# A change to a kernel

A Trainium2 kernel in Tile for eight cores. Each change is traced through the code before it is run; then its result is given, and at the end why.

## The inputs

From the reference program:

~~~python
D_MODEL = 1024
BATCH = 1
SEQ = 4096
DEPTH = 1
HEAD_DIM = 64
ATTN_WIDTH = D_MODEL // 2
N_ATTN_HEADS = ATTN_WIDTH // HEAD_DIM
SG_WIDTH = D_MODEL // 2
SG_GROUP_DIM = 64
N_SG_GROUPS = SG_WIDTH // SG_GROUP_DIM
SG_CHUNK = 128
MEM_WIDTH = D_MODEL // 2
N_MEM_HEADS = 4
MEM_HEAD_DIM = MEM_WIDTH // N_MEM_HEADS
N_MEM = 256
D_MIX = ATTN_WIDTH + SG_WIDTH + MEM_WIDTH
IN_WIDTHS = (ATTN_WIDTH, ATTN_WIDTH, ATTN_WIDTH, ATTN_WIDTH,
             2 * SG_WIDTH, SG_WIDTH,
             MEM_WIDTH, MEM_WIDTH)
IN_WIDTH = sum(IN_WIDTHS)
DILATED_CONFIGS = ((128, 1), (512, 4), (2048, 16))
BAND_BLOCK = 64
N_REL_BUCKETS = 32
REL_MAX_DISTANCE = 1024
EPS = 1e-6
NEG_BIG = -1e30
kernel_name = "hybrid_dilated_sgu_memory_layer"
_first_inputs = setup_float32
_narrow_inputs = setup_float32
~~~

The reference program's inputs, by name, type and shape, before any split over the cores:

~~~text
x: bfloat16 [1, 4096, 1024]
mem: bfloat16 [1, 256, 1024]
norm_g: bfloat16 [1, 1024]
mem_norm_g: bfloat16 [1, 1024]
w_in: bfloat16 [1, 1024, 4608]
sg_ln_g: bfloat16 [1, 512]
sg_ln_b: bfloat16 [1, 512]
sg_w: bfloat16 [1, 8, 128, 128]
sg_b: bfloat16 [1, 8, 128]
w_mem_kv: bfloat16 [1, 1024, 1024]
w_out: bfloat16 [1, 1536, 1024]
rel_bias: bfloat16 [32, 8]
final_norm_g: bfloat16 [1024]
~~~

## The kernel

This version passes the check below.

~~~python
import math
from contextlib import ExitStack
import ml_dtypes
import numpy as np
import concourse.bass as bass
from concourse import mybir
from concourse.libnrt import PhysicalAddress, get_dma_mask_from_physical, logical_to_physical_core_id
F32 = mybir.dt.float32
BF = mybir.dt.bfloat16
ACT = mybir.ActivationFunctionType
ALU = mybir.AluOpType
AX = mybir.AxisListType
BIG = 1.0e30
BRK, LATE = -1.0, -2.0
GROUPS = [list(range(8))]
CFG = ((1, 1, 32), (4, 4, 8), (16, 16, 2))
def input_shard_spec():
    all8 = ("core_a", "core_b", "hbm")
    return {"rel_bias": (None, all8), "w_mem_kv": (None, None, all8)}
def _bucket(rel):
    half, max_exact = 16, 8
    ret = (rel > 0).astype(np.int32) * half
    n = np.abs(rel)
    large = max_exact + (np.log(np.maximum(n, 1).astype(np.float32) / max_exact)
                         / math.log(1024 / max_exact) * (half - max_exact)).astype(np.int32)
    large = np.minimum(large, half - 1)
    return (ret + np.where(n < max_exact, n, large)).astype(np.int32)
def _onehot():
    oh = np.zeros((32, 3 * 129), np.float32)
    rel = np.arange(129) - 64
    for c, (d, _, _) in enumerate(CFG):
        b = _bucket(rel * d)
        oh[b, c * 129 + np.arange(129)] = 1.0
    return oh
def kernel(tc, ins, outs):
    ET = mybir.EngineType
    with tc.manual_schedule(engines={ET.PE, ET.DVE, ET.Activation, ET.SP, ET.Pool}):
        _body(tc, ins, outs)
def send_rows(tc, cc, ogs, ob, sems):
    w = 1024 // len(ogs)
    for arm in tc.SwitchCoreId([mybir.EngineType.Pool], n=512):
        phys, masks, r = _peers(arm)
        dst = PhysicalAddress.from_phys(phys(0))
        for h, og in enumerate(ogs):
            if r == 0:
                continue
            cc.remote_dma(og[:, r, :], ob[:, w * h:w * h + w], remote_sem=sems[h], pid=dst.pnc,
                          routing_id=arm.pa.rid, dma_engine_mask=masks[r])
def wait_rows(tc, cc, ogs, sems):
    for h, og in enumerate(ogs):
        for arm in tc.SwitchCoreId([mybir.EngineType.Pool], n=512):
            phys, masks, r = _peers(arm)
            if r == 0:
                cc.wait_inc(sems[h], sum(bin(m).count("1") for m in masks[1:]), acquire=[og])
def _peers(arm):
    base = arm.logical - arm.logical % 8
    def phys(r):
        return logical_to_physical_core_id(base + r, arm.node_id_4, trn_type="TRN2")
    return phys, [get_dma_mask_from_physical(phys(r), phys(0)) for r in range(8)], arm.logical % 8
def _body(tc, ins, outs):
    nc = tc.nc
    x, mem, w_in = ins["x"], ins["mem"], ins["w_in"]
    out = outs[0]
    with ExitStack() as st:
        E = st.enter_context
        cst = E(tc.tile_pool(name="cst", bufs=1))
        wp = E(tc.tile_pool(name="wp", bufs=5))
        wop = E(tc.tile_pool(name="wop", bufs=3))
        wk = E(tc.tile_pool(name="wk", bufs=2))
        w1 = E(tc.tile_pool(name="w1", bufs=1))
        wk3 = E(tc.tile_pool(name="wk3", bufs=2))
        wk4 = E(tc.tile_pool(name="wk4", bufs=4))
        pj = E(tc.tile_pool(name="pj", bufs=2, space=bass.MemoryType.PSUM))
        ps = E(tc.tile_pool(name="ps", bufs=3, space=bass.MemoryType.PSUM))
        wk8 = E(tc.tile_pool(name="wk8", bufs=7))
        pt = E(tc.tile_pool(name="pt", bufs=2, space=bass.MemoryType.PSUM))
        po = E(tc.tile_pool(name="po", bufs=1, space=bass.MemoryType.PSUM))
        dr = E(tc.tile_pool(name="dr", bufs=1, space=bass.MemoryType.DRAM))
        eye = nc.inline_tensor(np.eye(128, dtype=np.float32).astype(ml_dtypes.bfloat16))
        oh_d = nc.inline_tensor(_onehot().astype(ml_dtypes.bfloat16))
        ident = cst.tile([128, 128], BF, name="ident")
        nc.scalar.dma_start(out=ident[:], in_=eye[:])
        gT = cst.tile([128, 8], BF, name="gT")
        nc.scalar.dma_start(out=gT[:], in_=ins["norm_g"][0].rearrange("(k p) -> p k", p=128))
        gF = cst.tile([128, 8], F32, name="gF")
        nc.vector.tensor_copy(gF[:], gT[:])
        oh = w1.tile([32, 387], BF, name="z")
        nc.scalar.dma_start(out=oh[:], in_=oh_d[:])
        rb = cst.tile([32, 1], BF, name="rb")
        nc.scalar.dma_start(out=rb[:], in_=ins["rel_bias"][:, :])
        mhalf = cst.tile([128, 4], F32, name="mhalf")
        nc.gpsimd.memset(mhalf[:], -0.5)
        pid = nc.sync.partition_id()
        xt = []
        for t in range(4):
            xx = cst.tile([128, 1024], BF, name=f"x{t}")
            nc.sync.dma_start(out=xx[:], in_=x[0, bass.ds(pid * 128 + 1024 * t, 128), :])
            xt.append(xx)
        def wload(c0):
            w = wp.tile([128, 8, 512], BF, name="w")
            nc.sync.dma_start(out=w[:], in_=w_in[0, :, c0:c0 + 512].rearrange("(k p) n -> p k n", p=128))
            return w
        wq = wload(0)
        wk_ = wload(512)
        wv = wload(1024)
        bB1 = wp.tile([128, 4096], BF, name="w")
        sv = bB1[:, 0:2048].rearrange("p (s t e) -> p s t e", s=8, t=4)
        memx = bB1[:, 2048:4096].rearrange("p (m d) -> p m d", m=2)
        sq = wop.tile([64, 8, 512], BF, name="wo")
        sk = wop.tile([64, 8, 512], BF, name="wo")
        bB2 = wop.tile([128, 4096], BF, name="wo")
        hmT = bB2[:, 0:2048].rearrange("p (k m) -> p k m", k=8)
        wm = bB2[:, 2048:3072].rearrange("p (k n) -> p k n", k=8)
        sgw = bB2[:, 3072:4096].rearrange("p (g q) -> p g q", g=8)
        mgT = cst.tile([128, 8], BF, name="mgT")
        nc.sync.dma_start(out=mgT[:], in_=ins["mem_norm_g"][0].rearrange("(k p) -> p k", p=128))
        nc.sync.dma_start(out=memx, in_=mem[0].rearrange("(m p) d -> p m d", p=128))
        nc.sync.dma_start(out=wm, in_=ins["w_mem_kv"][0].rearrange("(k p) n -> p k n", p=128))
        nc.sync.dma_start(out=sgw, in_=ins["sg_w"][0].rearrange("g p q -> p g q"))
        wvv = wload(2560)
        sgb = cst.tile([128, 8], BF, name="sgb")
        nc.sync.dma_start(out=sgb[:], in_=ins["sg_b"][0].rearrange("g p -> p g"))
        lng = cst.tile([128, 512], BF, name="lng")
        lnb = cst.tile([128, 512], BF, name="lnb")
        nc.sync.dma_start(out=lng[:], in_=ins["sg_ln_g"][0:1, :].to_broadcast([128, 512]))
        nc.sync.dma_start(out=lnb[:], in_=ins["sg_ln_b"][0:1, :].to_broadcast([128, 512]))
        def rstd_of(ssq, n, scale, name):
            v = wk.tile([128, n], F32, name=name + "v")
            nc.vector.tensor_scalar(v[:], ssq, scale, 1e-6, ALU.mult, ALU.add)
            r = wk.tile([128, n], F32, name=name + "r")
            nc.gpsimd.tensor_tensor(r[:], v[:], mhalf[:, 0:n], ALU.pow)
            return r
        hT = cst.tile([128, 8, 512], BF, name="hT")
        xr = []
        ssqs = []
        for t in range(4):
            junk = w1.tile([128, 1024], BF, name="junk")
            ssq = wk4.tile([128, 1], F32, name="ssq")
            nc.scalar.activation(junk[:], xt[t][:], ACT.Square, accum_out=ssq[:])
            ssqs.append(ssq)
        def x_rstd(t):
            v = wk4.tile([128, 1], F32, name="xrv")
            nc.vector.tensor_scalar(v[:], ssqs[t][:], 1.0 / 1024, 1e-6, ALU.mult, ALU.add)
            r = wk4.tile([128, 1], F32, name="xrr")
            nc.gpsimd.tensor_tensor(r[:], v[:], mhalf[:, 0:1], ALU.pow)
            xr.append(r)
        tps = {}
        def x_scale(t):
            xs = wk.tile([128, 1024], BF, name="xs")
            nc.vector.tensor_scalar(xs[:], xt[t][:], xr[t][:], None, ALU.mult)
            tp = pt.tile([128, 8, 128], BF, name="pt")
            for k in range(8):
                nc.tensor.transpose(tp[:, k, :], xs[:, 128 * k:128 * k + 128], ident[:])
            tps[t] = tp
        def x_out(t):
            kd = (8, 6, 5, 4)[t]
            nc.vector.tensor_tensor(hT[:, 0:kd, 128 * t:128 * t + 128], tps[t][:, 0:kd, :],
                                    gT[:, 0:kd].unsqueeze(2).to_broadcast([128, kd, 128]), ALU.mult)
            for k in range(kd, 8):
                nc.scalar.mul(hT[:, k, 128 * t:128 * t + 128], tps[t][:, k, :], gF[:, k:k + 1])
        rbB = wk.tile([32, 128], BF, name="at")
        nc.vector.memset(rbB[:], -1.0)
        gy = cst.tile([128, 8, 512], BF, name="gy")
        vt = gy[:].rearrange("p a b -> p (a b)").bitcast(F32)[:, 0:1152].rearrange("p (c t) -> p c t", c=3)
        nc.gpsimd.memset(vt, BIG)
        V1 = cst.tile([128, 33, 1, 65], BF, name="V1")
        V4 = cst.tile([128, 9, 4, 65], BF, name="V4")
        V16 = cst.tile([128, 3, 16, 65], BF, name="V16")
        Vs = (V1, V4, V16)
        vm = cst.tile([128, 2, 4, 129], BF, name="vm")
        pL = [cst.tile([128, 4, 256], BF, name=f"pL{i}") for i in range(2)]
        def pool_init():
            for V in Vs:
                nc.gpsimd.memset(V[:, :, :, 64:65], 2.0)
                nc.gpsimd.memset(V[0:64, 0, :, 0:64], 0.0)
            for V, m in ((V1, 32), (V4, 8), (V16, 2)):
                nc.gpsimd.memset(V[64:128, m, :, :], 0.0)
            nc.gpsimd.memset(vm[:, :, :, 128:129], 2.0)
            for p in pL:
                nc.gpsimd.memset(p[:, :, 0:64], 0.0)
        x_rstd(0)
        x_rstd(1)
        x_scale(0)
        x_rstd(2)
        x_scale(1)
        x_out(0)
        x_rstd(3)
        x_scale(2)
        x_out(1)
        x_scale(3)
        x_out(2)
        x_out(3)
        pool_init()
        nc.vector.tensor_scalar(rbB[:], rbB[:], rb[:], None, ALU.mult)
        acc = ps.tile([128, 512], F32, name="S")
        nc.tensor.matmul(acc[:, 0:387], rbB[:], oh[:], start=True, stop=True)
        nc.vector.tensor_copy(vt[:, :, 0:129], acc[:, 0:387].rearrange("p (c t) -> p c t", c=3))
        vtd = dr.tile([128 * 1152], F32, name="vtd")
        nc.sync.dma_start(out=vtd[:].rearrange("(p f) -> p f", p=128), in_=vt.rearrange("p c t -> p (c t)"))
        Bt = cst.tile([128, 3, 256], F32, name="Bt")
        for c in range(3):
            a = vtd[384 * c:384 * c + 127 * 1151 + 256]
            src = bass.AP(tensor=a.tensor, offset=a.offset, ap=[[1151, 128], [1, 256]])
            nc.sync.dma_start(out=Bt[:, c, :], in_=src)
        QK2 = cst.tile([128, 2, 4, 8, 128], BF, name="QKT")
        nc.gpsimd.memset(QK2[64:128], 0.0)
        QKT = QK2[0:64]
        V_d = dr.tile([4096, 64], BF, name="V_d")
        mssq = wk.tile([128, 2], F32, name="mssq")
        mxs = {}
        def m_scale(m):
            xs = wk.tile([128, 1024], BF, name="xs")
            nc.vector.tensor_scalar(xs[:], memx[:, m, :], mr[:, m:m + 1], None, ALU.mult)
            mxs[m] = xs
        def m_out(m):
            tp = pt.tile([128, 8, 128], BF, name="pt")
            for k in range(8):
                nc.tensor.transpose(tp[:, k, :], mxs[m][:, 128 * k:128 * k + 128], ident[:])
            nc.vector.tensor_tensor(hmT[:, :, 128 * m:128 * m + 128], tp[:],
                                    mgT[:].unsqueeze(2).to_broadcast([128, 8, 128]), ALU.mult)
        sgT = bB1[:, 2048:3072].rearrange("p (g q) -> p g q", g=8)
        for a, w in ((0, wq), (1, wk_)):
            for b in range(4):
                if a == 1 and b == 0:
                    for m in range(2):
                        junk = w1.tile([128, 1024], BF, name="junk")
                        nc.scalar.activation(junk[:], memx[:, m, :], ACT.Square, accum_out=mssq[:, m:m + 1])
                    mr = rstd_of(mssq[:], 2, 1.0 / 1024, "mr")
                if a == 1 and 1 <= b <= 2:
                    m_scale(b - 1)
                if a == 1 and b >= 2:
                    m_out(b - 2)
                acc = pj.tile([128, 512], F32, name="pj")
                for k in range(8):
                    nc.tensor.matmul(acc[:], w[:, k, 128 * b:128 * b + 128], hT[:, k, :], start=(k == 0), stop=(k == 7))
                sc = -0.125 if a == 0 else 1.0
                nc.scalar.mul((sq, sk)[a][:, 2 * b, :], acc[0:64, :], sc)
                nc.vector.tensor_scalar((sq, sk)[a][:, 2 * b + 1, :], acc[64:128, :], sc, None, ALU.mult)
        with tc.collective(replica_groups=GROUPS, shared_outs=[QKT], sems=1) as cc:
            inc = 0
            for a, src in ((0, sq), (1, sk)):
                inc += cc.remote_dma_broadcast_einops(
                    QKT[:, a], src[:].rearrange("e s (t i) -> e s t i", t=4),
                    remote_sem=cc.sems[0], rearrange="R e S t i -> S e t R i")
            cc.wait_inc(cc.sems[0], inc, acquire=[QKT])
        QTf = QK2[:, 0].rearrange("e t r i -> e (t r i)")
        KTf = QK2[:, 1].rearrange("e t r i -> e (t r i)")
        for t in range(4):
            acc = pj.tile([128, 512], F32, name="pj")
            for k in range(8):
                nc.tensor.matmul(acc[:], hT[:, k, 128 * t:128 * t + 128], wv[:, k, :], start=(k == 0), stop=(k == 7))
            if t == 1:
                tp = pt.tile([128, 8, 128], BF, name="pt")
                for g in range(8):
                    nc.tensor.transpose(tp[:, g, :], sgw[:, g, :], ident[:])
                nc.vector.tensor_copy(sgT, tp[:])
            eng = nc.scalar.copy if t % 2 else nc.vector.tensor_copy
            eng(sv[:, :, t, :], acc[:].rearrange("p (s e) -> p s e", s=8))
        with tc.collective(replica_groups=GROUPS, shared_outs=[V_d[:]], sems=1) as cc:
            inc = cc.remote_dma_broadcast_einops(
                V_d[:].rearrange("(t r p) e -> t r p e", t=4, r=8), sv,
                remote_sem=cc.sems[0], rearrange="R p S t e -> S t R p e")
            cc.wait_inc(cc.sems[0], inc, acquire=[V_d[:]])
        warm = wk.tile([128, 4], F32, name="mmt")
        nc.scalar.activation(warm[:], mhalf[:], ACT.Gelu_apprx_tanh)
        acc = pj.tile([128, 512], F32, name="pj")
        for k in range(8):
            nc.tensor.matmul(acc[:, 0:256], wm[:, k, :], hmT[:, k, :], start=(k == 0), stop=(k == 7))
        kvs = wk.tile([128, 256], BF, name="at")
        nc.scalar.copy(kvs[:], acc[:, 0:256])
        kvT = cst.tile([128, 8, 256], BF, name="kvT")
        with tc.collective(replica_groups=GROUPS, shared_outs=[kvT[:]], sems=1) as cc:
            inc = cc.remote_dma_broadcast_einops(kvT[:], kvs[:], remote_sem=cc.sems[0], repeat="R p m -> S p R m")
            cc.wait_inc(cc.sems[0], inc, acquire=[kvT[:]])
        def proj_half(w, t, acc, half):
            for k in range(4 * half, 4 * half + 4):
                nc.tensor.matmul(acc[:], hT[:, k, 128 * t:128 * t + 128], w[:, k, :], start=(k == 0), stop=(k == 7))
        def proj(w, t):
            acc = ps.tile([128, 512], F32, name="S")
            proj_half(w, t, acc, 0)
            proj_half(w, t, acc, 1)
            return acc
        ya = [cst.tile([128, 8, 64], BF, name=f"ya{t}") for t in range(4)]
        ym = [gy[:, t, :] for t in range(4)]
        ys = [cst.tile([128, 512], BF, name=f"ys{t}") for t in range(4)]
        ga = [gy[:, 4 + t, :] for t in range(4)]
        wu = wload(2048)
        def mixing(t, vh, u):
            acc = pj.tile([128, 512], F32, name="pj")
            for g in range(8):
                nc.tensor.matmul(acc[:, 64 * g:64 * g + 64], sgT[:, g, :], vh[:, 64 * g:64 * g + 64], start=True, stop=True)
            mx = wk.tile([128, 8, 64], F32, name="tf")
            nc.vector.tensor_tensor(mx[:], acc[:].rearrange("p (g e) -> p g e", g=8), sgb[:].unsqueeze(2).to_broadcast([128, 8, 64]), ALU.add)
            nc.vector.scalar_tensor_tensor(ys[t][:], mx[:].rearrange("p g e -> p (g e)"), 0.5, u[:], ALU.mult, ALU.mult)
        def vv_unit(t):
            vv = wk.tile([128, 512], BF, name="yg")
            nc.scalar.activation(vv[:], proj(wvv, t)[:], ACT.Gelu_apprx_tanh)
            bs = wk.tile([128, 6], F32, name="bs")
            nc.vector.bn_stats(bs[:], vv[:])
            mv = wk.tile([128, 2], F32, name="mv")
            nc.vector.bn_aggr(mv[:], bs[:])
            r = rstd_of(mv[:, 1:2], 1, 1.0, "lr")
            vh = wk.tile([128, 512], BF, name="mpT")
            nc.vector.tensor_scalar(vh[:], vv[:], mv[:, 0:1], r[:], ALU.subtract, ALU.mult)
            nc.vector.tensor_tensor(vh[:], vh[:], lng[:], ALU.mult)
            nc.vector.tensor_tensor(vh[:], vh[:], lnb[:], ALU.add)
            return vh
        def u_unit(t):
            u = wk.tile([128, 512], BF, name="mp")
            nc.scalar.activation(u[:], proj(wu, t)[:], ACT.Gelu_apprx_tanh)
            return u
        vh0 = vv_unit(0)
        vh1 = vv_unit(1)
        wqm = wload(3584)
        wgm = wload(4096)
        for q, (m, p0) in enumerate(((0, 64), (1, 0), (1, 64), (2, 0))):
            nc.sync.dma_start(out=V16[p0:p0 + 64, m, :, 0:64], in_=V_d[1024 * q:1024 * q + 1024].rearrange("(p r) e -> p r e", r=16))
        v4 = V_d[:].rearrange("(m h p r) e -> h r p m e", m=8, h=2, r=4)
        for r4 in range(4):
            nc.sync.dma_start(out=V4[64:128, 0:8, r4, 0:64], in_=v4[0, r4])
            nc.sync.dma_start(out=V4[0:64, 1:9, r4, 0:64], in_=v4[1, r4])
        v1 = V_d[:].rearrange("(m h p) e -> h p m e", h=2, p=64)
        nc.sync.dma_start(out=V1[64:128, 0:32, 0, 0:64], in_=v1[0])
        nc.sync.dma_start(out=V1[0:64, 1:33, 0, 0:64], in_=v1[1])
        u0 = u_unit(0)
        vh2 = vv_unit(2)
        mixing(0, vh0, u0)
        u1 = u_unit(1)
        mixing(1, vh1, u1)
        vh3 = vv_unit(3)
        u2 = u_unit(2)
        mixing(2, vh2, u2)
        u3 = u_unit(3)
        qmT = cst.tile([128, 4, 512], BF, name="qmT")
        def gate_unit(w, t, dst, mul=False):
            acc = pj.tile([128, 512], F32, name="pj")
            proj_half(w, t, acc, 0)
            yield 1.05
            proj_half(w, t, acc, 1)
            th = wk.tile([128, 512], F32, name="tf")
            nc.scalar.activation(th[:], acc[:], ACT.Tanh, scale=0.5)
            yield 1.05
            if mul:
                gb = wk.tile([128, 512], BF, name="yg")
                nc.vector.scalar_tensor_tensor(gb[:], th[:], 1.0, acc[:], ALU.add, ALU.mult)
                nc.gpsimd.tensor_tensor(dst[:], gb[:], dst[:], ALU.mult)
                gated.add(id(dst))
            else:
                nc.vector.scalar_tensor_tensor(dst[:], th[:], 1.0, acc[:], ALU.add, ALU.mult)
            gated.add(id(dst))
        gated = set()
        def qm_unit(h):
            acc = pj.tile([128, 512], F32, name="pj")
            for k in range(8):
                nc.tensor.matmul(acc[:], wqm[:, k, 128 * h:128 * h + 128], hT[:, k, :], start=(k == 0), stop=(k == 7))
                if k == 3:
                    yield 1.05
            nc.scalar.mul(qmT[:, h, :], acc[:], -(128.0 ** -0.5))
            yield 1.05
        def mem_kv_unit():
            tp = pt.tile([128, 8, 128], BF, name="pt")
            for h in range(4):
                for m in range(2):
                    nc.tensor.transpose(tp[:, 4 * m + h, :], kvT[:, 4 + h, 128 * m:128 * m + 128], ident[:])
            for m in range(2):
                nc.vector.tensor_copy(vm[:, m, :, 0:128], tp[:, 4 * m:4 * m + 4, :])
            yield 0.6
        mem_p, mem_pT = {}, {}
        def mem_S(u):
            t, h2 = u // 2, u % 2
            S = ps.tile([128, 2, 256], F32, name="S")
            for hh in range(2):
                h = 2 * h2 + hh
                nc.tensor.matmul(S[:, hh, :], qmT[:, h, 128 * t:128 * t + 128], kvT[:, h, :], start=True, stop=True)
            mt = wk.tile([128, 4], F32, name="mmt")
            nc.vector.tensor_reduce(mt[:, 0:2], S[:], AX.X, ALU.min)
            p = wk.tile([128, 2, 256], BF, name="mp")
            for hh in range(2):
                nc.scalar.activation(p[:, hh, :], S[:, hh, :], ACT.Exp, bias=mt[:, hh:hh + 1], scale=-1.0)
            mem_p[u] = p
        def mem_T(u):
            p = mem_p.pop(u)
            T = pt.tile([128, 4, 128], BF, name="pt")
            for hh in range(2):
                for m in range(2):
                    nc.tensor.transpose(T[:, 2 * hh + m, :], p[:, hh, 128 * m:128 * m + 128], ident[:])
            pT = wk.tile([128, 4, 128], BF, name="mpT")
            nc.scalar.copy(pT[:], T[:])
            mem_pT[u] = pT
        def mem_O(u):
            t, h2 = u // 2, u % 2
            pT = mem_pT.pop(u)
            o = po.tile([128, 2, 129], F32, name="o")
            for hh in range(2):
                h = 2 * h2 + hh
                for m in range(2):
                    nc.tensor.matmul(o[:, hh, :], pT[:, 2 * hh + m, :], vm[:, m, h, :], start=(m == 0), stop=(m == 1))
            assert id(ym[t]) in gated
            mem_done.add(u)
            rl = wk.tile([128, 2], F32, name="rl")
            nc.vector.reciprocal(rl[:], o[:, :, 128])
            for hh in range(2):
                h = 2 * h2 + hh
                sl = ym[t][:, 128 * h:128 * h + 128]
                nc.vector.scalar_tensor_tensor(sl, o[:, hh, 0:128], rl[:, hh:hh + 1], sl, ALU.mult, ALU.mult)
        wo = []
        def wo_load(k3):
            w = wop.tile([128, 4, 1024], BF, name="wo")
            nc.sync.dma_start(out=w[:], in_=ins["w_out"][0, 512 * k3:512 * k3 + 512, :].rearrange("(k p) n -> p k n", p=128))
            wo.append(w)
        def filler():
            mixing(3, vh3, u3)
            yield 0.3
            wgs = wload(3072)
            wga = wload(1536)
            for k3 in range(3):
                wo_load(k3)
            units = [qm_unit(0), mem_kv_unit(), qm_unit(1), qm_unit(2), qm_unit(3)]
            gs = [gate_unit(wgs, t, ys[t], mul=True) for t in range(4)]
            gm = [gate_unit(wgm, t, ym[t]) for t in range(4)]
            gg = [gate_unit(wga, t, ga[t]) for t in range(4)]
            units += [gm[0], gs[0], gg[0], gm[1], gs[1], gm[2], gm[3], gg[1], gs[2], gg[2], gs[3], gg[3]]
            for unit in units:
                active[0] = True
                yield from unit
                active[0] = False
                yield 0.0
        active = [False]
        mem_done = set()
        def ready(t):
            return (merged.get(t, 99) <= now[0] - 2 and 2 * t + 1 in mem_done
                    and id(ga[t]) in gated and id(ys[t]) in gated)
        def out_full(t):
            while not ready(t):
                yield BRK
            yield from gateB(t)
            yield from trA(t)
            yield from trB(t)
            for n in range(2):
                accs[t] = {n: pj.tile([128, 512], F32, name="pj")[:]}
                for k in range(12):
                    nc.tensor.matmul(accs[t][n], yTs[t][:, k, :], wo[k // 4][:, k % 4, 512 * n:512 * n + 512], start=(k == 0), stop=(k == 11))
                    if k % 4 == 3:
                        if k == 11:
                            z_add(t, n)
                        yield 1.05
        def outs_early():
            yield from out_full(0)
            i = now[0]
            sq = norm(0)
            later(i + 1, lambda: next(sq))
            later(i + 1, lambda: next(sq))
            later(i + 2, lambda: scale(0))
            later(i + 3, lambda: apply(0))
            later(i + 3, send0)
            yield from out_full(1)
        def later(i, f):
            events.setdefault(i, []).append(f)
        mem_at = {}
        w = {}
        yTs, accs, ygs, zs, obs = {}, {}, {}, {}, {}
        def trA(t):
            yield LATE
            yT = wk.tile([128, 12, 128], BF, name="yT")
            yTs[t] = yT
            for b, src in ((1, ys[t]), (2, ym[t])):
                tp = pt.tile([128, 4, 128], BF, name="pt")
                for k in range(4):
                    nc.tensor.transpose(tp[:, k, :], src[:, 128 * k:128 * k + 128], ident[:])
                nc.scalar.copy(yT[:, 4 * b:4 * b + 4, :], tp[:])
                yield 0.3
            yield BRK
        def mmA(t, pool):
            if pool is pj:
                accs[t] = [pj.tile([128, 512], F32, name="pj")[:] for _ in range(2)]
            else:
                accs[t] = [ps.tile([128, 2, 256], F32, name="S")[:].rearrange("p a b -> p (a b)") for _ in range(2)]
            for n in range(2):
                for k in range(4, 12):
                    nc.tensor.matmul(accs[t][n], yTs[t][:, k, :], wo[k // 4][:, k % 4, 512 * n:512 * n + 512], start=(k == 4), stop=False)
                    if k == 7:
                        yield 1.05
                yield 1.05
        def gateB(t):
            yg = wk.tile([128, 512], BF, name="yg")
            nc.vector.tensor_tensor(yg[:], ya[t][:].rearrange("p r e -> p (r e)"), ga[t][:], ALU.mult)
            ygs[t] = yg
            yield BRK
        def trB(t):
            yield LATE
            tp = pt.tile([128, 4, 128], BF, name="pt")
            for k in range(4):
                nc.tensor.transpose(tp[:, k, :], ygs[t][:, 128 * k:128 * k + 128], ident[:])
            nc.scalar.copy(yTs[t][:, 0:4, :], tp[:])
            yield 0.3
            yield BRK
        def mmB(t):
            yT, acc = yTs[t], accs[t]
            for n in range(2):
                sl = slice(512 * n, 512 * n + 512)
                for k in range(4):
                    nc.tensor.matmul(acc[n], yT[:, k, :], wo[0][:, k, sl], start=False, stop=(k == 3))
                yield 1.05
                z_add(t, n)
        def z_add(t, n):
            if n == 0:
                if t % 2:
                    z = hT[:, 0:4, :].rearrange("p a b -> p (a b)").bitcast(F32)
                else:
                    z = w1.tile([128, 1024], F32, name="z")[:]
                zs[t] = (z, wk4.tile([128, 2], F32, name="ssq2"))
            sl = slice(512 * n, 512 * n + 512)
            nc.vector.tensor_tensor(zs[t][0][:, sl], accs[t][n], xt[t][:, sl], ALU.add)
        def norm(t):
            z, ssq = zs[t]
            junk = w1.tile([128, 1024], BF, name="junk")
            for n in range(2):
                sl = slice(512 * n, 512 * n + 512)
                nc.scalar.activation(junk[:, sl], z[:, sl], ACT.Square, scale=1.0 / 32, accum_out=ssq[:, n:n + 1])
                yield BRK
        def scale(t):
            z, ssq = zs[t]
            v = wk.tile([128, 1], F32, name="frv")
            nc.vector.scalar_tensor_tensor(v[:], ssq[:, 0:1], 1e-6, ssq[:, 1:2], ALU.add, ALU.add)
            r = wk.tile([128, 1], F32, name="frr")
            nc.gpsimd.tensor_tensor(r[:], v[:], mhalf[:, 0:1], ALU.pow)
            obs[t] = (wk.tile([128, 1024], BF, name="xs"), r)
        def apply(t):
            ob, r = obs[t]
            z, ssq = zs[t]
            w = 256 if t == 3 else 512
            for n in range(1024 // w):
                sl = slice(w * n, w * n + w)
                nc.vector.scalar_tensor_tensor(ob[:, sl], z[:, sl], r[:], fg[:, sl], ALU.mult, ALU.mult)
        def store(t, ogs):
            w = 1024 // len(ogs)
            with tc.If(pid == 0):
                for n, og in enumerate(ogs):
                    nc.sync.dma_start(out=out[0, 1024 * t + 128:1024 * t + 1024, w * n:w * n + w].rearrange("(r p) c -> p r c", p=128), in_=og[:, 1:8, :])
                nc.sync.dma_start(out=out[0, 1024 * t:1024 * t + 128, :], in_=obs[t][0][:])
        def og_pair():
            return [wp.tile([128, 8, 512], BF, name="w")[:] for _ in range(2)]
        def send0():
            ogs = og_pair()
            with tc.collective(replica_groups=GROUPS, shared_outs=ogs, sems=2, alternate_barrier_sems=True) as cc:
                cc.wait_entry_barrier(synchronizes=ogs)
                send_rows(tc, cc, ogs, obs[0][0], cc.sems)
                wait_rows(tc, cc, ogs, cc.sems)
            events.setdefault(now[0] + 2, []).append(lambda: store(0, ogs))
        OD = dr.tile([2, 4096, 34], F32, name="OD")
        Ls = {}
        nl = [0]
        def att_S(c, tiles):
            d, R, NM = CFG[c]
            kind = [(64 if n == 0 else 0, 192 if n == NM - 1 else 256) for r, n in tiles]
            if c == 0:
                t, j0 = tiles[0][1] // 8, tiles[0][1] % 8
                if j0 == 0:
                    Ls[t] = wk.tile([128, 3, 8, 34], F32, name="L")
                os_ = Ls[t][:, 0, j0:j0 + 4, :]
            else:
                os_ = wk8.tile([128, 4, 34], F32, name="os")[:]
            mt = os_[:, :, 33]
            if all(k[0] for k in kind) or all(k[1] == 192 for k in kind):
                p = pL[nl[0] % 2]
                nl[0] += 1
            else:
                p = wk3.tile([128, 4, 256], BF, name="p")
                if kind[0][0]:
                    nc.gpsimd.memset(p[:, 0, 0:64], 0.0)
                if kind[3][1] == 192:
                    nc.gpsimd.memset(p[:, 3, 192:256], 0.0)
            Ss = []
            for h in range(2):
                S = ps.tile([128, 2, 256], F32, name="S")
                Ss.append(S)
                for ii in range(2):
                    r, n = tiles[2 * h + ii]
                    lo, hi = kind[2 * h + ii]
                    q0 = r + d * 128 * n
                    k0 = r + d * (128 * n - 64 + lo)
                    nk = hi - lo
                    nc.tensor.matmul(S[:, ii, lo:hi], QTf[:, q0:q0 + 127 * d + 1:d], KTf[:, k0:k0 + (nk - 1) * d + 1:d], start=True, stop=True)
            for h in range(2):
                s2 = wk4.tile([128, 2, 256], F32, name="s2")
                for ii in range(2):
                    i = 2 * h + ii
                    lo, hi = kind[i]
                    nc.vector.tensor_tensor_reduce(s2[:, ii, lo:hi], Ss[h][:, ii, lo:hi], Bt[:, c, lo:hi], 1.0, 3.0e38, ALU.add, ALU.min, mt[:, i:i + 1])
                    nc.scalar.activation(p[:, i, lo:hi], s2[:, ii, lo:hi], ACT.Exp, bias=mt[:, i:i + 1], scale=-1.0)
            return c, tiles, kind, os_, p
        def att_T(stt):
            c, tiles, kind, os_, p = stt
            T = pt.tile([128, 4, 2, 128], BF, name="pt")
            pT = wk3.tile([128, 4, 2, 128], BF, name="pT")
            for i in range(4):
                lo, hi = kind[i]
                nc.tensor.transpose(T[:, i, 0, :], p[:, i, 0:128], ident[:])
                nc.tensor.transpose(T[:, i, 1, :], p[:, i, 128:256], ident[:])
            nc.vector.tensor_copy(pT[:], T[:])
            return c, tiles, kind, os_, pT
        def att_O(stt):
            c, tiles, kind, os_, pT = stt
            d, R, NM = CFG[c]
            V = Vs[c]
            o = po.tile([128, 4, 65], F32, name="o")
            for i, (r, n) in enumerate(tiles):
                nc.tensor.matmul(o[:, i, :], pT[:, i, 0, :], V[:, n, r, :], start=True, stop=False)
                nc.tensor.matmul(o[:, i, :], pT[:, i, 1, :], V[:, n + 1, r, :], start=False, stop=True)
            nc.scalar.copy(os_[:, :, 0:32].bitcast(BF), o[:, :, 0:64])
            nc.scalar.copy(os_[:, :, 32:33], o[:, :, 64:65])
            if d > 1:
                r0, n0 = tiles[0]
                base = d * 128 * n0
                dst = OD[c - 1, base:base + 128 * d, :].rearrange("(p r) e -> p r e", r=d)[:, r0:r0 + 4, :]
                nc.sync.dma_start(out=dst, in_=os_)
        def merge_load(t):
            for c in (2, 1):
                nc.sync.dma_start(out=Ls[t][:, c], in_=OD[c - 1, 1024 * t:1024 * t + 1024].rearrange("(j p) e -> p j e", p=128))
        def merge(t):
            L = Ls.pop(t)
            lv, tv = L[:, :, :, 32], L[:, :, :, 33]
            ve = nc.vector if t == 3 else nc.gpsimd
            M = wk.tile([128, 8], F32, name="M")
            nc.vector.tensor_reduce(M[:], tv.rearrange("p c j -> p j c"), AX.X, ALU.min)
            f = wk.tile([128, 3, 8], F32, name="f")
            ve.tensor_tensor(f[:], M[:].unsqueeze(1).to_broadcast([128, 3, 8]), tv, ALU.subtract)
            nc.scalar.activation(f[:], f[:], ACT.Exp)
            yield
            fl = wk.tile([128, 3, 8], F32, name="fl")
            ve.tensor_tensor(fl[:], f[:], lv, ALU.mult)
            ls = wk.tile([128, 8], F32, name="ls")
            ve.tensor_tensor(ls[:], fl[:, 0], fl[:, 1], ALU.add)
            ve.tensor_tensor(ls[:], ls[:], fl[:, 2], ALU.add)
            yield
            nc.vector.reciprocal(ls[:], ls[:])
            ve.tensor_tensor(f[:], f[:], ls[:].unsqueeze(1).to_broadcast([128, 3, 8]), ALU.mult)
            fo = w1.tile([128, 3, 8, 64], BF, name="fo")
            at = wk.tile([128, 8, 64], BF, name="at")
            ve.tensor_tensor(fo[:], L[:, :, :, 0:32].bitcast(BF), f[:].unsqueeze(3).to_broadcast([128, 3, 8, 64]), ALU.mult)
            ve.tensor_tensor(fo[:, 0], fo[:, 0], fo[:, 1], ALU.add)
            ve.tensor_tensor(at[:], fo[:, 0], fo[:, 2], ALU.add)
            with tc.collective(replica_groups=GROUPS, shared_outs=[ya[t][:]], sems=1) as cc:
                inc = cc.remote_dma_broadcast_einops(ya[t][:], at[:], remote_sem=cc.sems[0], rearrange="R p S e -> S p R e")
                cc.wait_inc(cc.sems[0], inc, acquire=[ya[t][:]])
        sched = []
        for t in range(4):
            if t % 2 == 0:
                sched += [(2, [(4 * g + i, t // 2) for i in range(4)], None) for g in range(4)]
            sched += [(1, [(i, 2 * t + g) for i in range(4)], (t, g - 2)) for g in range(2)]
            sched += [(0, [(0, 8 * t + 4 * g + i) for i in range(4)], (t, g)) for g in range(2)]
        fg = cst.tile([128, 1024], BF, name="fg")
        nc.sync.dma_start(out=fg[:], in_=ins["final_norm_g"][:].unsqueeze(0).to_broadcast([128, 1024]))
        merged = {}
        now = [0]
        fill = filler()
        credit = [0.0]
        first = outs_early()
        def run_fill(budget, early=False):
            credit[0] += budget
            while active[0] and (credit[0] > 0 or not early):
                c = next(fill, None)
                credit[0] -= c or 0.0
            blocked = active[0]
            floor = 0.0 if early else -1.1
            while credit[0] > (0.0 if blocked else floor):
                if not blocked:
                    c = next(first, None)
                    blocked = c is None or c == BRK or (c == LATE and early)
                    if not blocked and c != LATE:
                        credit[0] -= c
                    continue
                c = next(fill, None)
                if c is None:
                    credit[0] = min(credit[0], 0.0)
                    break
                credit[0] -= c
        def run_tail(budget):
            credit[0] = budget
            while credit[0] > 0:
                c = next(fill, None)
                if c is None:
                    c = next(first, None)
                if c is None:
                    break
                credit[0] -= max(c, 0.0)
        def drain():
            while next(fill, None) is not None:
                pass
            for c in first:
                pass
        def right_edges():
            for p in pL:
                nc.gpsimd.memset(p[:, :, 192:256], 0.0)
        events = {8: [right_edges]}
        pend_T = pend_O = None
        n = len(sched)
        PER = 1.8
        def after_O(i, mg):
            if mg is None:
                return
            t, g = mg
            if g == -1:
                merge_load(t)
            elif g == 1 and t < 3:
                def mm():
                    m = merge(t)
                    next(m)
                    yield
                    next(m)
                    yield
                    for _ in m:
                        pass
                    merged[t] = now[0]
                m = mm()
                for k in range(1, 4):
                    events.setdefault(i + k, []).append(lambda: next(m, None))
        for i in range(n):
            now[0] = i
            c, tiles, mg = sched[i]
            cur = att_S(c, tiles) + (mg,)
            for ev in events.pop(i, ()):
                ev()
            run_fill(PER / 2, early=True)
            nxt = None
            if i - 3 in mem_at:
                mem_O(mem_at[i - 3])
            u = len(mem_at)
            if u < 8 and id(ym[u // 2]) in gated and i - 1 not in mem_at:
                mem_at[i] = u
                mem_S(mem_at[i])
            if pend_T is not None:
                nxt = att_T(pend_T[:5]) + (pend_T[5],)
            if i - 1 in mem_at:
                mem_T(mem_at[i - 1])
            run_fill(PER / 2)
            if pend_O is not None:
                att_O(pend_O[:5])
                after_O(i, pend_O[5])
            pend_O, pend_T = nxt, cur
        def flush(i):
            for k in sorted(events):
                if k <= i:
                    for ev in events.pop(k):
                        ev()
        def run(*gens):
            for g in gens:
                for _ in g:
                    pass
        def late_mem(i):
            if i - 3 in mem_at:
                mem_O(mem_at[i - 3])
            if i - 1 in mem_at:
                mem_T(mem_at[i - 1])
        assert len(mem_at) == 8
        now[0] = n
        flush(n)
        run_tail(1.0)
        late_mem(n)
        last = att_T(pend_T[:5])
        run_tail(1.0)
        att_O(pend_O[:5])
        after_O(n, pend_O[5])
        run_tail(1.6)
        late_mem(n + 1)
        att_O(last)
        m3 = merge(3)
        next(m3)
        now[0] = n + 4
        run_tail(2.0)
        late_mem(n + 2)
        flush(n + 4)
        drain()
        run(trA(2), norm(1))
        next(m3)
        scale(1)
        run(gateB(2), m3)
        apply(1)
        og1, og2 = og_pair(), og_pair()
        og3 = wp.tile([128, 2, 8, 256], BF, name="w")
        og3 = [og3[:, 0], og3[:, 1], kvT[:], qmT[:].rearrange("p h n -> p (h n)").rearrange("p (r c) -> p r c", r=8)]
        full = og1 + og2 + og3
        with tc.collective(replica_groups=GROUPS, shared_outs=full, sems=8, alternate_barrier_sems=True) as cc:
            cc.wait_entry_barrier(synchronizes=full)
            sems = cc.sems
            run(mmA(2, ps))
            send_rows(tc, cc, og1, obs[1][0], sems[0:2])
            run(trB(2), mmB(2), trA(3), norm(2))
            scale(2)
            wait_rows(tc, cc, og1, sems[0:2])
            store(1, og1)
            apply(2)
            run(gateB(3))
            send_rows(tc, cc, og2, obs[2][0], sems[2:4])
            run(mmA(3, pj), trB(3), mmB(3), norm(3))
            wait_rows(tc, cc, og2, sems[2:4])
            store(2, og2)
            scale(3)
            apply(3)
            send_rows(tc, cc, og3, obs[3][0], sems[4:8])
            wait_rows(tc, cc, og3, sems[4:8])
        store(3, og3)
~~~

## The check

Each version is built for the chip and then run in the instruction-level simulator with its race detector on. The run must end, and the outputs must be finite and agree with the reference within bounds. A version can fail by a data race, a semaphore race, a deadlock, NaN or inf, wrong values, a read of memory that it has not written, or a refusal by the build. The simulator fills memory that was never written with NaN and refuses most reads of bytes that still belong to an earlier tile. Tile gives a tile its slot at its first write; tiles of one tag take their slots in the order in which the code first writes them, while other ready work may be reordered; a deadlock over slots is found when the kernel is built.

## Change 1, to the kernel above

~~~diff
--- before.py
+++ after.py
@@ -431,10 +431,12 @@
             return (merged.get(t, 99) <= now[0] - 2 and 2 * t + 1 in mem_done
                     and id(ga[t]) in gated and id(ys[t]) in gated)
         def out_full(t):
+            while not (2 * t + 1 in mem_done and id(ys[t]) in gated):
+                yield BRK
+            yield from trA(t)
             while not ready(t):
                 yield BRK
             yield from gateB(t)
-            yield from trA(t)
             yield from trB(t)
             for n in range(2):
                 accs[t] = {n: pj.tile([128, 512], F32, name="pj")[:]}
@@ -450,9 +452,10 @@
             sq = norm(0)
             later(i + 1, lambda: next(sq))
             later(i + 1, lambda: next(sq))
-            later(i + 2, lambda: scale(0))
-            later(i + 3, lambda: apply(0))
-            later(i + 3, send0)
+            later(i + 1.9, lambda: scale(0))
+            later(i + 2, lambda: apply(0, 0))
+            later(i + 2.5, lambda: apply(0, 1))
+            later(i + 2.5, send0)
             yield from out_full(1)
         def later(i, f):
             events.setdefault(i, []).append(f)
@@ -525,11 +528,11 @@
             r = wk.tile([128, 1], F32, name="frr")
             nc.gpsimd.tensor_tensor(r[:], v[:], mhalf[:, 0:1], ALU.pow)
             obs[t] = (wk.tile([128, 1024], BF, name="xs"), r)
-        def apply(t):
+        def apply(t, half=None):
             ob, r = obs[t]
             z, ssq = zs[t]
             w = 256 if t == 3 else 512
-            for n in range(1024 // w):
+            for n in range(1024 // w) if half is None else (half,):
                 sl = slice(w * n, w * n + w)
                 nc.vector.scalar_tensor_tensor(ob[:, sl], z[:, sl], r[:], fg[:, sl], ALU.mult, ALU.mult)
         def store(t, ogs):
@@ -715,13 +718,18 @@
                 m = mm()
                 for k in range(1, 4):
                     events.setdefault(i + k, []).append(lambda: next(m, None))
+        def flush(i):
+            for k in sorted(events):
+                if k <= i:
+                    for ev in events.pop(k):
+                        ev()
         for i in range(n):
             now[0] = i
             c, tiles, mg = sched[i]
             cur = att_S(c, tiles) + (mg,)
-            for ev in events.pop(i, ()):
-                ev()
+            flush(i)
             run_fill(PER / 2, early=True)
+            flush(i + 0.5)
             nxt = None
             if i - 3 in mem_at:
                 mem_O(mem_at[i - 3])
@@ -737,12 +745,8 @@
             if pend_O is not None:
                 att_O(pend_O[:5])
                 after_O(i, pend_O[5])
+            flush(i + 0.9)
             pend_O, pend_T = nxt, cur
-        def flush(i):
-            for k in sorted(events):
-                if k <= i:
-                    for ev in events.pop(k):
-                        ev()
         def run(*gens):
             for g in gens:
                 for _ in g:
~~~

### Trace

**Step 1. The hunks.**
- `out_full`: `trA(t)` moves ahead of the `ready(t)` loop, behind a weaker condition (`mem_done`, `ys` gated). It touches tags `yT` and `pt`, and the credit spent by `first`.
- `outs_early`: `scale(0)` goes to i+1.9, the halves of `apply` to i+2 and i+2.5, `send0` to i+2.5. It touches tags `xs`, `frv`, `frr` and `w`.
- `apply`: an optional half.
- `flush` moves above the loop, and runs at i, i+0.5 and i+0.9.

**Step 2. Does the early `trA(0)` read finished data?** It reads `ys[0]` and `ym[0]`. Its guard needs `2 * t + 1 in mem_done`, set in `mem_O`, whose `scalar_tensor_tensor` into `ym` is emitted in the same call, and `id(ys[t]) in gated`, added after the Pool multiply. No later code writes either tile. `yT` has two slots for t=0 and t=1; t=2 first writes after `drain()`, when `yTs[0]` has had its last matmul. Each `pt` tile is filled and copied between two yields. This closes.

**Step 3. The events.** `sorted(events)` is a list copy, so an event that adds a key does no harm. If i+1.9 and (i+1)+0.9 differ in the last bit, `scale(0)` still runs before `apply(0, 0)` at i+2, because keys are sorted. Both halves of `ob` are emitted before `send0`: they share key i+2.5 and were appended in that order. With t=0, `w = 512`, and halves 0 and 1 cover 1024 columns. The conditional in the `for` header parses as the iterable. `og_pair` needs two `w` slots; `wu` and `wqm` are past their last use by then. These close.

**Step 4. What does the moved `trA` do to the interleaving of `first` and `fill`?** `z_add` for odd t uses no new tile: `z = hT[:, 0:4, :]...bitcast(F32)`. All gate units read `hT[:, k, ...]` for k=0..7. So every gate unit must be emitted before `z_add(1, 0)`. No line asserts that; only the credits decide it. Can `first` now get there sooner?

The credits are run by hand: 0.9 per call, gate steps 1.05 and 1.05, then the closing 0.0. The late call finishes an active unit and lets `first` go down to -1.1.
- i=0..4: `mixing`, qm0, kv, qm1..qm3; credit -0.3.
- i=5: gm0, -0.6. i=6: gs0, -0.9. i=7..8: gg0, gm1 begun, -0.45. i=9: gm1 done, gs1 begun, -0.75. i=10: gs1 done. i=11 late: gm2 done, -0.3.
- Where credit hits exactly zero (i=3, 7, 10) rounding may go either way; both branches meet again one iteration later.

`mem_at` gets u=0 at 6, u=1 at 8, u=2 at 10 and u=3 at 12, so `mem_O(1)` is emitted in the middle of i=11 and `mem_O(3)` at i=15.

**Step 5. The earlier order from i=11.** `out_full(0)` waits for i=14, as `merged[0]` is 12. i=12: gm3. i=13: gg1. i=14..15: `gateB`, gs2, `trA`. i=16: gg2, `trB`. i=17..19: six matmul steps. i=20 late: `gateB(1)`, gs3 begun. i=21: gs3 done, `trA(1)`. i=22 early: `trB(1)` yields `LATE`, so gg3 starts; late: gg3 finishes. Only then do the matmuls of t=1 begin. The fill was complete before `z_add(1, 0)`, by a narrow margin.

**Step 6. The changed order from i=11.**
- i=11 late: credit -0.3, unblocked, so `trA(0)` runs: -0.9, then `BRK`.
- i=12..13: gm3 done, gg1 begun, -0.45.
- i=14: gg1 done; `gateB(0)`, `BRK`; gs2 begun, -0.75.
- i=15: gs2 done; `trB(0)`, -0.3.
- i=16: three matmul steps, -1.65. i=17: two, -1.95. i=18: the sixth, -1.2, with `z_add(0, 1)`.
- i=19 early: -0.3. Late: 0.6; `out_full(0)` returns. `out_full(1)` passes its first guard at once (`mem_O(3)` and gs1 are past), and `trA(1)` spends 0.6, then `BRK`. Credit is zero.

The fill still owes gg2, gs3 and gg3.

**Step 7. Onward, both roundings of that zero.**
- Zero not above 0: i=20 early, `ready(1)` holds (`merged[1]` is 16), `gateB(1)`, `BRK`, gg2 begun; late, gg2 done, `trB(1)`, -0.6. i=21 early: 0.3, matmul, -0.75. Late: 0.15, matmul, -0.9, matmul at k=11 with `z_add(1, 0)`. gs3 and gg3 are not emitted yet.
- Zero a hair above 0: gg2 begun at i=19; i=20 late, gg2 done, `gateB(1)`, -0.3. i=21 early: `LATE` blocks, gs3 begun; late, gs3 done, `trB(1)`, -0.9. i=22: two matmul steps, -1.2. i=23 late: 0.6, the third, with `z_add(1, 0)`. gg3 is not emitted yet; `run_tail` takes it from `fill` afterwards.

On either branch gg3 (t=3, destination `ga[3]`) reads `hT` after the overwrite; on the first, gs3 too.

**Step 8. Is it caught as a race or a foreign read?** The bytes belong to the same tile `hT`, and Tile tracks its accesses, so the late gate matmul waits for the DVE write. It is an ordered read of wrong contents.

**Step 9. What values?** `z_add(1, 0)` writes 512 fp32 columns, which are `hT[:, 0:2, :]`. The unit for t=3 reads columns 384..511 of k=0 and k=1: fp32 columns 192..255 and 448..511. Every second bf16 there is the low half of an fp32 sum. Those bits are close to random, and about one pattern in 256 has the all-ones exponent. Over 128 partitions × 128 low halves that gives about 64 inf or NaN entries, and others of huge size. A matmul spreads one such entry over its whole token row: `acc`, then `ga[3]`, then `yg`, the projection and the output rows of t=3.

**Step 10. Other places.** `mem_at` still reaches eight: gm3 ends by i=13, and u=7 is placed at i=20. `send0` runs at i=21 and its store at 23, inside the loop. The order of collectives is kept: merge(1) at 16, `send0`, merge(2) at 24.

**Step 11. Weighing.** One fault, certain on both roundings: `z_add(1, 0)` overwrites `hT` before gg3 is emitted. Slots, events and semaphores close. NaN or inf is expected from the reinterpreted low halves; merely finite wrong values are the less likely form.

Verdict before the run: it produces NaN or inf (chance of passing: 4 in 100).

### Result

The version produced NaN or inf.

~~~text
concourse.bass_interp.WorkerFailure: Worker process crashed during simulation: 2 (exit code 1), 4 (exit code 1), 5 (exit code 1), 6 (exit code 1), 7 (exit code 1), 8 (exit code 1)
Worker 2 raised bass_rust.NonfiniteError: the PE array's copy of I-3250's weights has 32 nan elements, 0.1953125%
(The other workers' errors are in this exception's `raised`, and on stderr.)
~~~

## Trying a fix

Steps 7 to 9 found it. Worker 2's 32 nan elements are 0.1953125% of 128 × 128 weights. One `hT[:, k, 384:512]` block holds 8192 low halves, and one in 256 gives 32. `I-3250` is likely a matmul of gg3 or gs3; `z_add(1, 0)` must follow both.

~~~diff
--- before.py
+++ after.py
@@ -439,4 +439,6 @@
             yield from gateB(t)
             yield from trB(t)
+            while t % 2 and len(gated) < 12:
+                yield BRK
             for n in range(2):
                 accs[t] = {n: pj.tile([128, 512], F32, name="pj")[:]}
~~~

`gated` reaches 12 ids, four each of `ys`, `ym` and `ga`, only after every gate unit has emitted its reads of `hT`. `BRK` hands the turn to `fill`, and `run_tail` and `drain` empty `fill` first, so the wait ends. Only gs3 can write a `yg` tile between `gateB(1)` and `trB(1)`, which two slots hold. The early `trA` and the new event times stay. A hidden fault around `send0` remains the main, small risk. Chance of passing: 91 in 100.

The patched version passed the check.

The pass confirms that holding t=1's matmuls until `len(gated)` is 12 is enough, though the patched version was not run on a chip; it does not show whether I-3250 belongs to gs3 or gg3. The patch cures the fault. It gives up emitting t=1's matmul steps between the last gate units, including the steps before `z_add(1, 0)`, which do not touch `hT`. The early `trA` and the event times stay. `z_add(3, 0)` already follows `drain()`.

## Why change 1 failed

The rule comes from the code: a part of `hT` may be reused as z only after the last matmul that reads that part is emitted, here the first-half matmuls of gg3 for the `hT[:, 0:2, :]` that `z_add(1, 0)` writes, because Tile keeps the order in which the accesses are written. Before the change only the credit order protected it: gg3 finished late at i=22 and `z_add(1, 0)` came later. A chip would be harmed too: the read is ordered after the overwrite, and `ga[3]` feeds the output.

The trace in hindsight. Steps 4 to 7 decided it: the question about `hT`, then the credits run by hand to `z_add(1, 0)` ahead of gg3 on both roundings. Step 9's 64 entries cover two k slices and the message's 32 fit one, which settles the doubt between non-finite and merely wrong values. Which unit owns I-3250, gs3 or gg3, stays open. Step 3 is loosely worded: the second half of `apply` alone shares key i+2.5 with `send0`, and the first half runs earlier, at i+2. The pass of the patched version agrees with step 11 that slots, events and semaphores close.

To carry over. When a change reorders generators that share a credit budget, list each buffer reused by alias, here `hT` as z, and check that every reader of the overwritten part is still emitted before the reuse.
